# A change to a kernel

A Trainium2 kernel in raw Bass. Each change is traced through the code before it is run; then its result is given, and at the end why.

## The inputs

From the reference program:

~~~python
D_MODEL = 1024
BATCH = 1
SEQ = 256
DEPTH = 2
N_MIXERS = 2
N_HEADS = 16
HEAD_DIM = D_MODEL // N_HEADS
BLOCK_Q = 128
POOL_WINDOWS = (2, 4, 8, 16)
N_POOL_GROUPS = len(POOL_WINDOWS)
POOL_GROUP = D_MODEL // N_POOL_GROUPS
D_FF = 2816
PLE_DIM = 256
EPS = 1e-6
N_MIXERS_2 = 3
HEAD_DIM_2 = 64
N_HEADS_2 = D_MODEL // HEAD_DIM_2
D_FF_2 = 4 * D_MODEL
ROPE_THETA = 10000.0
NORM_EPS = 1e-6
NEG_INF = -1e30
NSA_KV_GROUPS = 4
NSA_CMP_LEN = 32
NSA_CMP_STRIDE = 16
NSA_CMP_HIDDEN = 4 * HEAD_DIM_2
NSA_SEL_LEN = 64
NSA_TOP_N = 16
NSA_WINDOW = 512
NSA_SEL_QBLOCK = 32
NSA_FORCE_BONUS = 1000.0
FOX_QBLOCK = 128
SWA_KV_HEADS = 2
SWA_WINDOW = 128
BAND_QBLOCK = 128
N_LAYERS_A = len(range(0, DEPTH, N_MIXERS_2))
N_LAYERS_B = len(range(1, DEPTH, N_MIXERS_2))
N_LAYERS_C = len(range(2, DEPTH, N_MIXERS_2))
_drawn_inputs = setup_inputs
def setup_inputs(seed=0):
    out = dict(first_inputs(seed))
    for name, value in second_inputs(seed + 1).items():
        if name != "x":
            out[name + "_2"] = value
    return out
def setup_inputs(seed=0):
    import zlib
    import numpy as np
    out = dict(_drawn_inputs(seed))
    spreads = {}
    factors = {'q_norm': 4.208, 'k_norm': 4.619, 'norm_ple': 5.321}
    for name, (base, spread) in spreads.items():
        noise = np.random.default_rng([zlib.crc32(name.encode()), seed]).standard_normal(out[name].shape)
        drawn = base * np.exp(spread * noise) if base else spread * noise
        out[name] = jnp.asarray(drawn.astype(out[name].dtype))
    for name, factor in factors.items():
        out[name] = (out[name] * factor).astype(out[name].dtype)
    return out
~~~

## The kernel

This version passes the check below. Parts that the changes do not touch are left out, as marked.

~~~python
from contextlib import ExitStack
import numpy as np
import concourse.bass as bass
from concourse import mybir
P = 128
TOKENS, DM = 256, 1024
TT = TOKENS // P
KC = DM // P
HEADS, DH = 16, 64
PAIRS = HEADS // 2
SLOT_HEAD = (0, 2, 1, 3)
PAIRED_HALVES = [(0, False), (2, True), (3, True), (1, False), (2, False), (0, True), (3, False), (1, True)]
GROUPS = 4
HG = HEADS // GROUPS
# ... lines 15 to 26 left out
NWIN = GROUPS * NCMP
# ... lines 28 to 31 left out
QSCALE = DH ** -0.5
NEG = -1e30
UNIT = 2048
RAW, RING = 3, 6
# ... lines 36 to 59 left out
QT, KT = 6144, 8192
# ... lines 61 to 63 left out
NSA_WIN = 3072
NSA_K, NSA_V = NSA_WIN, NSA_WIN + 960
NSA_DUP = 9216
# ... lines 67 to 73 left out
NSA_ROUND = [("slc", 0), ("win", 0), ("cmp", None), ("slc", 1), ("win", 1)]
NSA_JOBS = 4 * len(NSA_ROUND)
# ... lines 76 to 83 left out
        self.sem = ctx.enter_context(nc.semaphore(name))
        self.free = free
        self.seen = {}
    def due(self, who, step=1, turn=None):
# ... lines 88 to 94 left out
        self.i, self.each, self.units = i, each, units
def network_kernel(nc, stream, x_in, consts_in, cols_in, p_in, count_in, table_in, out):
# ... lines 97 to 107 left out
    with ctx:
# ... lines 109 to 116 left out
        w_hi, w_lo = sb("w_hi", RING * UNIT, f32r), sb("w_lo", RING * UNIT, f32r)
        hT = sb("hT", 2 * KC * TOKENS + HGAP + MOVE, f32r)
        raw = sb("raw", RAW * UNIT)
# ... lines 120 to 134 left out
        ps = ctx.enter_context(nc.psum_tensor("ps", [P, 8 * 512], f32))
        def bank(b, a=0, n=512):
            return ps[:, b * 512 + a:b * 512 + a + n]
        def at(off, n):
            return arena[:, off:off + n]
        def f(ap):
            return ap.bitcast(f32)
        NST = [(at(0, 1024), at(3584, 512)), (at(ACT_AT, 1024), at(KT + 512, 512))]
        LOGS = sil[:, 0:1024], spare[:, 0:512]
        LOGW = [(at(2048, 1024), at(3072, 512)), (at(QT, 1024), at(KT, 512)),
                (at(1024, 1024), at(QT + 1024, 512)), (at(KT + 1024, 1024), at(QT + 1536, 512))]
# ... lines 146 to 150 left out
        QS = [sil[:, 0:512], sil[:, 512:1024]]
        GATES_T, HIDC = at(NSA_TURNED + 768, TOKENS), at(NSA_WIN + 256, 2 * CMP_HID)
        HIDK, HIDV = at(NSA_WIN + 768, 256), at(ACT_AT, 1024)
# ... lines 154 to 198 left out
        def unit_cols(t, u, a, n):
            s = (u % RING) * UNIT
            return t[:, s + a:s + a + n]
# ... lines 202 to 214 left out
        raw_in = [S(f"raw_in{r}") for r in range(RAW)]
        hi_done, lo_done, unit_used = S("hi_done"), S("lo_done"), S("unit_used")
# ... lines 217 to 238 left out
        cos_done, rot_full, rope_done, dup_full, dup_act, taken, nsa_v = (
            S("cos_done"), S("rot_full"), S("rope_done"), S("dup_full"), S("dup_act"), S("taken"), S("nsa_v"))
# ... lines 241 to 243 left out
        hidc_ready, cmp_full, cmp_kv = S("hidc_ready"), S("cmp_full"), S("cmp_kv")
# ... lines 245 to 249 left out
        split = {"act": 0, "dve": 0}
# ... lines 251 to 256 left out
        def _(sp):
            view = stream.rearrange("(n r) p c -> n r p c", r=RAW)
            def first(r):
                sp.dma_start(raw[:, r * UNIT:(r + 1) * UNIT], view[0, r]).then_inc(raw_in[r].sem, 16)
            def piece(k):
                r, a = divmod(k, 4)
                sig = raw_in[r] if a == 3 else piece_in[k]
                sp.dma_start(raw[:, r * UNIT + a * 512:r * UNIT + (a + 1) * 512], view[0, r, :, a * 512:(a + 1) * 512]).then_inc(sig.sem, 16)
# ... lines 265 to 274 left out
            with sp.Fori(1, units_total // RAW) as n:
                for r in range(RAW):
                    sp.wait_ge(lo_done.sem, n * RAW + (r - RAW + 1))
                    sp.dma_start(raw[:, r * UNIT:(r + 1) * UNIT], view[n, r]).then_inc(raw_in[r].sem, 16)
# ... lines 279 to 283 left out
        def _(pe):
            me = "pe"
            def unit_ready(u, t=None):
                pe.wait_ge(lo_done.sem, u + 1 + (t.i * t.units if t else 0))
            def three(dst, a_hi, a_lo, b_hi, b_lo, start, stop, begun=None):
                mm = nc.tensor.matmul(dst, a_hi, b_hi, start=start, stop=False, skip_group_check=True)
                if begun:
                    mm.then_inc(begun.sem, 1)
                nc.tensor.matmul(dst, a_hi, b_lo, start=False, stop=False, skip_group_check=True)
                return nc.tensor.matmul(dst, a_lo, b_hi, start=False, stop=stop, skip_group_check=True)
            def columns(us, fresh=False, mid={}, own=None, before={}):
# ... lines 295 to 302 left out
                for k in range(KC):
# ... lines 304 to 311 left out
                    for tok in range(TT):
                        if k == 0 and tok in before:
                            pe.wait_ge(*before[tok])
                        mm = three(bank(banks[tok]), lhs(hT_hi, k, tok), lhs(hT_lo, k, tok), unit_cols(w_hi, u, a, 512),
                                   unit_cols(w_lo, u, a, 512), k == 0, k == KC - 1)
                        if (k, tok) == (KC - 1, 0):
                            mm.then_inc(proj_full.sem, 1)
                    if k % per == per - 1:
                        mm.then_inc(unit_used.sem, 1)
            def tile3(dst, u, a, b_hi, b_lo, start, stop):
                return three(dst, unit_cols(w_hi, u, a, P), unit_cols(w_lo, u, a, P), b_hi, b_lo, start, stop)
            def half(b0, m):
                return bank(b0 + m // 2, (m % 2) * TOKENS, TOKENS)
            def up(us, b0, tiles, full, fresh, t=None, mid={}, h=(hT_hi, hT_lo)):
                per = KC // len(us)
                for k in range(KC):
                    if k in mid:
                        mid[k]()
                    u = us[k // per]
                    if k % per == 0:
                        unit_ready(u, t)
# ... lines 333 to 354 left out
            def project_rows(u, k, hi, lo, mid={}, banks=range(4)):
                for b in banks:
# ... lines 357 to 362 left out
                    mm = three(out_bank(b), hi[:, tok * P:(tok + 1) * P], lo[:, tok * P:(tok + 1) * P], unit_cols(w_hi, v, a, 512),
                               unit_cols(w_lo, v, a, 512), k == 0, k == KC - 1, unit_used if (k, b) == (KC - 1, 3) else None)
# ... lines 365 to 368 left out
            def turn_rows():
                for tok, copied in enumerate((copied_act, copied_dve)):
                    pe.wait_ge(*rows_copied.due(me))
                    pe.wait_ge(*copied.due(me))
                    for c in range(KC):
                        mm = nc.tensor.matmul(turned_bank(c)[:, tok * P:(tok + 1) * P], at(tok * DM + c * P, P), ROOTS[tok],
                                              start=True, stop=True, skip_group_check=True)
# ... lines 376 to 379 left out
            def spread(b):
                pe.wait_ge(*rstd_ready.due(me))
                for tok in range(TT):
                    mm = nc.tensor.matmul(bank(b, TOKENS + tok * P, P), rstd[:, tok:tok + 1].broadcast_to((P, P)), ident, start=True, stop=True, skip_group_check=True)
                mm.then_inc(rstd_full.sem, 1)
            def sums(s):
# ... lines 386 to 391 left out
                for tok in range(TT):
                    mm = nc.tensor.matmul(bank(7, tok * P, P), at(SQUARES + tok * P, P), K("ones").broadcast_to((P, P)), start=tok == 0, stop=True, skip_group_check=True)
# ... lines 394 to 409 left out
            def down_tiles(u, h, banks, first=False, last=False):
                for b in banks:
                    for c in range(HC):
                        mm = three(out_bank(b), lhs(hid_hi, h + c, b % 2), lhs(hid_lo, h + c, b % 2), unit_cols(w_hi, u, c * DM + b // 2 * 512, 512),
                                   unit_cols(w_lo, u, c * DM + b // 2 * 512, 512), first and c == 0, last and c == HC - 1)
# ... lines 415 to 429 left out
            def ffn(s, u0):
                def up_rows(us, b0, fresh, t, mid):
                    for k in range(KC):
# ... lines 433 to 444 left out
                        for tok in range(TT):
                            mm = three(bank(b0 + tok), lhs(hT_hi, k, tok), lhs(hT_lo, k, tok), unit_cols(w_hi, u, a, 512), unit_cols(w_lo, u, a, 512),
# ... lines 447 to 618 left out
            def fox(s, u0):
# ... lines 620 to 687 left out
                def weighted(g):
# ... lines 689 to 696 left out
                    for pair in range(HG // 2):
                        for tile in range(TT):
                            for j in (2 * pair, 2 * pair + 1):
# ... lines 700 to 702 left out
                                if tile == 0:
                                    nc.tensor.matmul(ps[r:r + DH, o:o + TOKENS], v, tA[:, s * 256:(s + 1) * 256], start=pair == 0, stop=False, skip_group_check=True)
                                else:
                                    mm = nc.tensor.matmul(ps[r:r + DH, o + P:o + TOKENS], v, tB[:, s * P:(s + 1) * P], start=False, stop=True, skip_group_check=True)
# ... lines 707 to 745 left out
            def nsa(s, u0):
                h_hi, h_lo = hT_of(s)
                heads_before = hT_ready.seen[me] + KC
                def q_of(h, a):
                    return arena[rows_of(h), QT + (h // (2 * HG) * HG + h % HG // 2 * 2 + h // HG % 2) * TOKENS + a:][:, 0:P]
# ... lines 751 to 763 left out
                def values(i, b, mid={}):
                    u = u0 + i
                    unit_ready(u)
                    for k in range(KC):
                        if k in mid:
                            mid[k]()
                        for m in range(2):
                            mm = three(half(b, m), lhs(h_hi, k, m), lhs(h_lo, k, m), unit_cols(w_hi, u, k * 256, 256),
                                       unit_cols(w_lo, u, k * 256, 256), k == 0 and m == 0, k == KC - 1)
                    mm.then_inc(unit_used.sem, 1)
                def compress_weights(i, b, kv, mid={}):
                    pe.wait_ge(*win_ready.due(me))
                    for j in range(CMP_LEN // 2):
# ... lines 777 to 782 left out
                        mm = three(bank(b, 0, CMP_HID)[0:WINP], hid_hi[:, w:w + WINP], hid_lo[:, w:w + WINP], unit_cols(w_hi, u, a, CMP_HID),
                                   unit_cols(w_lo, u, a, CMP_HID), j == 0, j == CMP_LEN // 2 - 1)
                        if j % 8 == 7:
                            mm.then_inc(unit_used.sem, 1)
                def rot(n, b):
                    pe.wait_ge(taken.sem, {1: 1, 2: 3, 3: 4, 4: 5, 5: 6, 6: 7, 7: 8}[n])
                    nc.tensor.matmul(bank(b), table("swap"), QS[(n - 1) % 2], start=True, stop=True).then_inc(rot_full.sem, 1)
# ... lines 790 to 792 left out
                def duplicate(off):
                    for g in range(GROUPS):
                        mm = nc.tensor.matmul(bank(4 + g // 2, (g % 2) * TOKENS, TOKENS), table("dup", (g % 2) * P, P),
                                              at(off + (g // 2) * TOKENS, TOKENS), start=True, stop=True, skip_group_check=True)
# ... lines 797 to 801 left out
                def duplicate_keys():
                    pe.wait_ge(rope_done.sem, 1)
# ... lines 804 to 810 left out
                def scores(n):
                    thread, g, br, pair = nsa_job(n)
                    a = 2 * thread
                    pe.wait_ge(rope_done.sem, {0: 3, 1: 4, 2: 5, 3: 5, 4: 5, 5: 6, 6: 6}.get(n // 2, 7))
                    if br == "cmp":
                        pe.wait_ge(cmp_kv.sem, 1)
                        for qt in range(TT):
                            for j in range(HG):
                                mm = nc.tensor.matmul(bank(a + j % 2, (qt * 2 + j // 2) * CPAD, CPAD), q_of(HG * g + j, qt * P), cmp_keys(HG * g + j), start=True, stop=True, skip_group_check=True)
# ... lines 820 to 824 left out
                    for r in range(2):
                        nc.tensor.matmul(bank(a + r, 0, 256), q_of(h + r, P), k_of(br, h + r, 256), start=True, stop=False, skip_group_check=True)
                    for r in range(2):
                        nc.tensor.matmul(bank(a + r, 256, P), q_of(h + r, 0), k_of(br, h + r, P), start=False, stop=False, skip_group_check=True)
                    mask = MASK_M.unsqueeze(1).broadcast_to((P, 2, P))
                    for r in range(2):
                        mm = nc.tensor.matmul(bank(a + r, P, 256).rearrange("p (t k) -> p t k", t=TT), IDENT_M, mask, start=False, stop=True, skip_group_check=True)
# ... lines 832 to 847 left out
                def weighted(n, then=None):
# ... lines 849 to 857 left out
                    else:
                        pe.wait_ge(rope_done.sem, 4)
                    tA, tB = turned_of(n)
                    o = 7 * 512 + thread * TOKENS
                    for r in range(2):
                        h = HG * g + 2 * pair + r
                        rows = slice(DH * r, DH * r + DH)
                        nc.tensor.matmul(ps[rows, o:o + TOKENS], v_of(br, h, 0), tA[:, r * 256:(r + 1) * 256], start=br == "slc" and thread == 0, stop=False, skip_group_check=True)
                        nc.tensor.matmul(ps[rows, o + P:o + TOKENS], v_of(br, h, 1), tB[:, r * P:(r + 1) * P], start=False, stop=False, skip_group_check=True)
                def weighted_cmp(first, pair):
                    for thread in range(2):
                        g = first + thread
                        mm = nc.tensor.matmul(bank(7, thread * TOKENS, TOKENS), CMP_V[:, g * 256 + pair * P:g * 256 + (pair + 1) * P], cmp_turned(thread),
                                              start=False, stop=True, skip_group_check=True)
# ... lines 872 to 878 left out
                def compress():
                    pe.wait_ge(*hid_cmp.due(me))
                    pe.wait_ge(*hidcV_ready.due(me))
                    for hf in range(2):
                        for fc in range(2):
                            nc.tensor.matmul(ps[DH * hf:DH * hf + DH, 5 * 512:5 * 512 + P], C("cmp_w2", fc * DH, DH), HIDK[:, fc * P:(fc + 1) * P],
                                             start=fc == 0, stop=fc == 1, skip_group_check=True)
                    for g in range(GROUPS):
                        for fc in range(2):
                            mm = nc.tensor.matmul(bank(5, P + g * DH, DH), HIDV[:, fc * 512 + g * P:fc * 512 + (g + 1) * P], C("cmp_w2", 128 + fc * DH, DH),
                                                  start=fc == 0, stop=fc == 1, skip_group_check=True)
                    mm.then_inc(cmp_full.sem, 1)
                def piece(k, b):
                    pe.wait_ge(hT_ready.sem, heads_before + k // 4 * 2 + k % 2 + 1)
                    if (k, b) == (0, 0):
                        pe.wait_ge(rope_done.sem, 7)
                        pe.wait_ge(cmp_kv.sem, 1)
                    v, tok = u0 + 15 + 2 * (k // 4) + b // 2, b % 2
                    unit_ready(v)
                    mm = three(out_of("nsa", b), lhs(hT_hi, k, tok), lhs(hT_lo, k, tok), unit_cols(w_hi, v, k % 4 * 512, 512), unit_cols(w_lo, v, k % 4 * 512, 512),
                               k == 0, k == KC - 1)
                    if (k, b) in ((3, 1), (KC - 1, 3)):
                        mm.then_inc(unit_used.sem, 1)
                    elif (k, b) == (3, 3):
                        mm.then_inc(unit_used.sem, 2)
                    elif k == KC - 1:
                        mm.then_inc(acc_full.sem, 1)
                def steady(n, fill=()):
                    transposed(n)
                    for k, b in fill:
                        piece(k, b)
                    weighted(n, n + 2 if n + 2 < NSA_JOBS else None)
# ... lines 911 to 938 left out
                compress_weights(10, 5, 1, {3: lambda: transposed(2), 10: lambda: weighted(2), 11: lambda: transposed(3)})
                pe.wait_ge(nsa_v.sem, 1)
                unit(12, 6, {4: lambda: weighted(3), 6: turn_hidden})
                pe.wait_ge(nsa_v.sem, 2)
                unit(13, 4, {1: lambda: rot(5, 6), 4: compress})
                pe.wait_ge(rope_done.sem, 5)
                unit(14, 6, {0: lambda: scores(4), 1: lambda: scores(5), 2: lambda: rot(6, 4), 5: lambda: transposed(4), 6: lambda: next_scores(6), 7: lambda: transposed(5)})
                next_scores(7)
                weighted_cmp(0, 0)
                rot(7, 6)
                steady(6, ((0, 0), (0, 2), (0, 1)))
                steady(7, ((2, 0),))
                steady(8, ((2, 2),))
                steady(9, ((2, 1),))
                weighted_cmp(0, 1)
                steady(10, ((1, 0), (1, 2)))
                steady(11, ((1, 1),))
                steady(12, ((3, 0), (3, 2)))
                steady(13, ((3, 1),))
                for n in (14, 15):
                    transposed(n)
                    next_scores(n + 2)
                weighted_cmp(2, 0)
                steady(16, ((4, 0), (4, 2)))
                steady(17, ((4, 1),))
                steady(18, ((6, 0), (6, 2)))
                steady(19, ((6, 1),))
# ... lines 966 to 975 left out
            def pool(s, u0):
# ... lines 977 to 984 left out
                for c in range(KC):
# ... lines 986 to 988 left out
                    for tt in range(TT):
                        rhs = unit_cols(w_hi, ub, (tt * 4 + c // 2) * TOKENS, TOKENS)
                        dst = bank(c // 2, (c % 2) * TOKENS, TOKENS)
                        nc.tensor.matmul(dst, pool_u(mixed_hid[0], mixed_h[0], c // 4, tt, c % 4 * P, P), rhs, start=tt == 0, stop=False, skip_group_check=True)
                        mm = nc.tensor.matmul(dst, pool_u(mixed_hid[1], mixed_h[1], c // 4, tt, c % 4 * P, P), rhs, start=False, stop=tt == 1, skip_group_check=True)
# ... lines 994 to 1023 left out
        def _(act):
            me = "act"
            def split_to(n, t=None):
                n = min(n, units_total)
                while split[me] < n:
                    u = split[me]
                    split[me] += 1
                    more = t.i * t.units if t else 0
                    act.wait_ge(raw_in[u % RAW].sem, 16 * (u // RAW + 1) + (t.i * (16 * t.units // RAW) if t else 0))
                    if u >= RING:
                        act.wait_ge(unit_used.sem, u - RING + 1 + more)
                    r = u % RAW
                    nc.scalar.activation(unit_cols(w_hi, u, 0, UNIT), raw[:, r * UNIT:(r + 1) * UNIT], ACT.Copy).then_inc(hi_done.sem, 1)
# ... lines 1037 to 1039 left out
            def piece_high(k):
                r, a = divmod(k, 4)
                act.wait_ge((raw_in[r] if a == 3 else piece_in[k]).sem, 16)
                ins = nc.scalar.activation(unit_cols(w_hi, r, a * 512, 512), raw[:, r * UNIT + a * 512:r * UNIT + (a + 1) * 512], ACT.Copy)
                if a == 3:
                    ins.then_inc(hi_done.sem, 1)
                    split[me] += 1
# ... lines 1047 to 1075 left out
            def ffn(s, u0):
# ... lines 1077 to 1105 left out
                split[me] += 3 * 6
                u += 24
                one(FFN_BLOCKS - 1, u)
            def mlp(s, u0):
# ... lines 1110 to 1128 left out
                split[me] += 2 * MLP_TURN * (MLP_TURNS - 1)
                u += 2 * MLP_TURN * MLP_TURNS
                one(MLP_BLOCKS - 1, u + 1, u + 6, free=u + 2)
            def evacuate(dst, parts=1, own=None):
# ... lines 1133 to 1135 left out
                nc.scalar.activation(dst, src if parts == 1 else src.rearrange("p (s d) -> p s d", s=parts), ACT.Copy, scale=rstd[:, 0:1]).then_inc(proj_free[0].sem, 1)
# ... lines 1137 to 1139 left out
            def stick(s, u0):
# ... lines 1141 to 1144 left out
                def queries(i):
                    for half in range(2):
                        act.wait_ge(*qk_full.due(me))
                        nc.scalar.activation(at(i * DM + QT + half * 512, 512), bank(6 - 3 * i + half), ACT.Copy, scale=q_gain8).then_inc(tr_act.sem, 1)
# ... lines 1149 to 1272 left out
            def nsa(s, u0):
                def copy_duplicates(kv):
                    for b in range(2):
                        act.wait_ge(*dup_full.due(me))
                        src = bank(4 + b).rearrange("p (g t) -> p g t", g=2)
                        dst = at(NSA_DUP + kv * 1024 + b * 512, 512).rearrange("p (g t) -> p g t", g=2)
                        nc.scalar.activation(dst[0:DH], src[0:DH], ACT.Copy)
                        nc.scalar.activation(dst[DH:P, :, 0:TOKENS - 1], src[DH:P, :, 1:TOKENS], ACT.Copy).then_inc(dup_act.sem, 1)
# ... lines 1281 to 1319 left out
                def copy_turned(n):
                    thread, g, br, pair = nsa_job(n)
                    act.wait_ge(*t_full.due(me))
                    if br == "cmp":
                        nc.scalar.activation(cmp_turned(thread), bank(2 * thread, 256, 256), ACT.Copy).then_inc(tA_done.sem, 1)
                    else:
                        nc.scalar.activation(turned_of(n)[0], bank(2 * thread), ACT.Copy).then_inc(tA_done.sem, 1)
# ... lines 1327 to 1357 left out
                copy_turned(0)
# ... lines 1359 to 1362 left out
                copy_turned(1)
# ... lines 1364 to 1366 left out
                copy_turned(2)
                exponentials(3)
                split_to(u0 + 15)
                copy_turned(3)
                hidden_exp(1)
                split_to(u0 + 16)
                hidden_keys()
                split_to(u0 + 18)
                exponentials(4)
                exponentials(5)
                copy_turned(4)
                copy_turned(5)
                exponentials(6)
                heads_high(0)
                exponentials(7)
                copy_turned(6)
                split_to(u0 + 20)
                exponentials_first(8)
                copy_turned(7)
                exponentials_second(8)
                scale(8)
                exponentials_first(9)
                copy_turned(8)
                exponentials_second(9)
                scale(9)
                exponentials_first(10)
                copy_turned(9)
# ... lines 1394 to 1397 left out
                copy_turned(10)
# ... lines 1399 to 1401 left out
                copy_turned(11)
                exponentials_second(12)
                scale(12)
                exponentials_first(13)
                copy_turned(12)
                exponentials_second(13)
                scale(13)
                copy_turned(13)
                exponentials(14)
                copy_turned(14)
                exponentials(15)
                copy_turned(15)
                exponentials(16)
                scale(16)
                heads_high(2)
                exponentials_first(17)
                copy_turned(16)
                exponentials_second(17)
                scale(17)
                exponentials_first(18)
                copy_turned(17)
# ... lines 1423 to 1425 left out
                copy_turned(18)
                exponentials_second(19)
                scale(19)
                copy_turned(19)
# ... lines 1430 to 1457 left out
            nc.scalar.activation(q_gain8, C("q_gain"), ACT.Copy, scale=QSCALE).then_inc(proj_free[0].sem, 3)
# ... lines 1459 to 1477 left out
        def _(dve):
            me = "dve"
            def split_to(n, t=None):
                n = min(n, units_total)
                while split[me] < n:
                    u = split[me]
                    split[me] += 1
                    dve.wait_ge(hi_done.sem, u + 1 + (t.i * t.units if t else 0))
                    r = u % RAW
                    nc.vector.tensor_tensor(unit_cols(w_lo, u, 0, UNIT), raw[:, r * UNIT:(r + 1) * UNIT], f(unit_cols(w_hi, u, 0, UNIT)),
                                            ALU.subtract).then_inc(lo_done.sem, 1)
# ... lines 1489 to 1491 left out
            def piece_low(k):
                r, a = divmod(k, 4)
                if a == 3:
                    dve.wait_ge(hi_done.sem, r + 1)
                else:
                    dve.wait_ge(*piece_hi.due(me))
                ins = nc.vector.tensor_tensor(unit_cols(w_lo, r, a * 512, 512), raw[:, r * UNIT + a * 512:r * UNIT + (a + 1) * 512],
                                              f(unit_cols(w_hi, r, a * 512, 512)), ALU.subtract)
                if a == 3:
                    ins.then_inc(lo_done.sem, 1)
                    split[me] += 1
                else:
                    ins.then_inc(piece_lo.sem, 1)
            def low(s, first, n=2):
                for c in range(first, first + n):
                    dve.wait_ge(*hT_hi_done.due(me))
                    nc.vector.scalar_tensor_tensor(chunk(hT_of(s)[1], c), xs(c), C("gains", s * KC + c, 1), f(chunk(hT_of(s)[0], c)), ALU.mult, ALU.subtract).then_inc(hT_ready.sem, 1)
# ... lines 1509 to 1521 left out
            def by_token(n):
                return R.unsqueeze(1).broadcast_to((P, n, TOKENS))
            def chunked(ap):
                return ap.rearrange("p (c t) -> p c t", t=TOKENS)
            def times_rstd(dst, src, scale=None):
                if scale is None:
                    return nc.vector.tensor_tensor(chunked(dst), chunked(src), by_token(2), ALU.mult)
                return nc.vector.scalar_tensor_tensor(chunked(dst), chunked(src), scale, by_token(2), ALU.mult, ALU.mult)
            def ffn(s, u0):
                def one(j, u, t=None):
# ... lines 1532 to 1545 left out
                    nc.vector.tensor_tensor(chunk(hid_of(s)[1], h, HC), bank(b0), f(chunk(hid_of(s)[0], h, HC)), ALU.subtract).then_inc(hid_split.sem, 1)
# ... lines 1547 to 1561 left out
                split[me] += 3 * 6
# ... lines 1563 to 1566 left out
            def mlp(s, u0):
                second = at(ACT_AT + 512, 512)
                def one(j, ahead, t=None):
# ... lines 1570 to 1578 left out
                    nc.vector.tensor_tensor(chunk(hid_lo, h, HC), at(ACT_AT, 512), f(chunk(hid_hi, h, HC)), ALU.subtract).then_inc(hid_split.sem, 1)
# ... lines 1580 to 1594 left out
                split[me] += 2 * MLP_TURN * (MLP_TURNS - 1)
# ... lines 1596 to 1651 left out
            def evacuate(dst, done, parts=1, own=None):
# ... lines 1653 to 1657 left out
                nc.vector.tensor_scalar(dst, src, rstd[:, 1:2], None, ALU.mult).then_inc(proj_free[1].sem, 1)
# ... lines 1659 to 1665 left out
            def transposed_low(g, b=None):
                dve.wait_ge(*hT_hi_done.due(me))
                nc.vector.tensor_tensor(chunk(mixed_h[1], 2 * g, 2), bank(6 + g % 2 if b is None else b), f(chunk(mixed_h[0], 2 * g, 2)), ALU.subtract).then_inc(hT_ready.sem, 1)
            def stick(s, u0):
# ... lines 1670 to 1676 left out
                def normed_heads(off):
                    rows = at(off, DM).rearrange("p (a d) -> p a d", d=DH)
                    dve.wait_ge(*rstdq_ready.due(me))
                    nc.vector.tensor_tensor(rows, rows, rstdq.unsqueeze(2).broadcast_to((P, HEADS, DH)), ALU.mult).then_inc(qn_ready.sem, 1)
# ... lines 1681 to 1685 left out
                def log_sigmoid(n):
                    dve.wait_ge(*nst_raw.due(me))
                    for z, l in zip(LOGW[n], LOGS):
                        ins = nc.vector.scalar_tensor_tensor(z, z, 0.0, l, ALU.min, ALU.subtract)
# ... lines 1690 to 1740 left out
            def slots(ap):
                return ap.rearrange("p (pair odd) -> p odd pair", odd=2).unsqueeze(3)
            def fox(s, u0):
                def columns_taken(i):
                    g, part = divmod(i, 3)
                    dve.wait_ge(unit_used.sem, u0 + 2 + i)
                    times_rstd(at((QT, KT)[part] + g * 512, 512), bank(4 + i % 4 if i else 1), None if part else QSCALE).then_inc(qk_taken.sem, 1)
# ... lines 1748 to 1756 left out
                def weights():
# ... lines 1758 to 1761 left out
                    nc.vector.tensor_tensor(A, A, slots(coefs[:, HG:2 * HG]).broadcast_to((P, 2, 2, 2 * P)), ALU.mult).then_inc(pA_ready.sem, 1)
# ... lines 1763 to 1765 left out
                def heads_low(g):
                    dve.wait_ge(*hT_hi_done.due(me))
                    nc.vector.tensor_tensor(heads_chunk(hid_lo, hT_lo, 2 * g, 2), HEADS_1 if g == 1 else bank(3), f(heads_chunk(hid_hi, hT_hi, 2 * g, 2)), ALU.subtract).then_inc(hT_ready.sem, 1)
# ... lines 1769 to 1776 left out
                step(nc.vector.scalar_tensor_tensor(LOGF, LOGF, 0.0, LOG1P, ALU.min, ALU.subtract))
                nc.vector.tensor_tensor_scan(MINUS_C, K("ones").broadcast_to((P, TOKENS)), LOGF, 0.0, ALU.mult, ALU.subtract).then_inc(c_ready.sem, 1)
# ... lines 1779 to 1782 left out
                nc.vector.tensor_tensor(FORGET[lower], MINUS_C[lower], f(FORGET[lower]), ALU.subtract).then_inc(forget_split.sem, 1)
# ... lines 1784 to 1816 left out
            def nsa(s, u0):
                gates = at(GATES, 96).rearrange("p (t h x) -> p t h x", t=TT, x=3)
                cmp_rows = TT * HG
                def take(used, b, dst, scale=None):
                    dve.wait_ge(unit_used.sem, used)
                    times_rstd(dst, bank(b), scale).then_inc(taken.sem, 1)
                def rope(n, b, dst):
                    dve.wait_ge(*rot_full.due(me))
                    dve.wait_ge(*cos_done.due(me))
                    q = QS[(n - 1) % 2]
                    x = q.rearrange("p (c t) -> p c t", c=2)
                    step(nc.vector.tensor_tensor(x, bank(b).rearrange("p (c t) -> p c t", c=2),
                                                 table("sin").unsqueeze(1).broadcast_to((P, 2, TOKENS)), ALU.mult))
                    nc.vector.tensor_tensor(dst, dst, q, ALU.add).then_inc(rope_done.sem, 1)
                def windows(kv):
                    dve.wait_ge(*dup_act.due(me, 2))
                    hf = CMP_LEN // 2
                    pos = C("cmp_pos", kv * hf, hf).unsqueeze(2).unsqueeze(3).broadcast_to((P, hf, GROUPS, NCMP))
                    src = at(NSA_DUP + kv * 1024, 1024).rearrange("p (g b j) -> p j g b", g=GROUPS, j=CMP_STRIDE)[:, 0:CMP_STRIDE:2]
                    dst = at(NSA_WIN + kv * 16 * NWIN, 16 * NWIN).rearrange("p (j g b) -> p j g b", j=hf, g=GROUPS)
                    q = hf // 2
                    nc.vector.tensor_tensor(dst[:, 0:q], src[:, :, :, 0:NCMP], pos[:, 0:q], ALU.add)
                    nc.vector.tensor_tensor(dst[:, q:hf], src[:, :, :, 1:NCMP + 1], pos[:, q:hf], ALU.add).then_inc(win_tmp.sem, 1)
                def low_windows(kv):
                    dve.wait_ge(*win_hi.due(me))
                    nc.vector.tensor_tensor(hid_lo[:, 0:NWIN * 16], at(NSA_WIN + kv * NWIN * 16, NWIN * 16), f(hid_hi[:, 0:NWIN * 16]), ALU.subtract).then_inc(win_ready.sem, 1)
                def maxima(n):
                    thread, g, br, pair = nsa_job(n)
                    a, c = 2 * thread, 4 * thread
                    dve.wait_ge(*s_full.due(me))
                    if br == "cmp":
                        S = exps(n)[0][:, 0:256]
                        m3 = K("cmp_mask").rearrange("p (t c) -> p t c", t=TT)
                        for qt in range(TT):
                            ins = nc.vector.tensor_tensor(S[:, qt * P:(qt + 1) * P].rearrange("p (r j c) -> p r j c", r=2, j=2),
                                                          two_banks(a)[:, :, qt * 2 * CPAD:(qt + 1) * 2 * CPAD].rearrange("p r (j c) -> p r j c", j=2),
                                                          m3[:, qt:qt + 1, :].unsqueeze(1).broadcast_to((P, 2, 2, CPAD)), ALU.add)
# ... lines 1854 to 1857 left out
                        nc.vector.tensor_tensor(rows, rows, m.unsqueeze(2).broadcast_to((P, cmp_rows, CPAD)), ALU.add).then_inc(max_ready.sem, 1)
# ... lines 1859 to 1872 left out
                def weights_second(n):
# ... lines 1874 to 1877 left out
                    if br == "cmp":
# ... lines 1879 to 1885 left out
                        step(nc.vector.tensor_tensor(c3, c3, K("cmp_valid").unsqueeze(2).broadcast_to((P, TT, HG)), ALU.mult))
                        nc.vector.tensor_tensor(rows, rows, coef.unsqueeze(2).broadcast_to((P, cmp_rows, CPAD)), ALU.mult).then_inc(pA_ready.sem, 1)
# ... lines 1888 to 1893 left out
                    nc.vector.tensor_tensor(A, A, coefs[:, c + 2:c + 4].unsqueeze(2).broadcast_to((P, 2, 2 * P)), ALU.mult).then_inc(pA_ready.sem, 1)
# ... lines 1895 to 1898 left out
                def copy_turned(n):
                    dve.wait_ge(*t_full.due(me))
                    nc.vector.tensor_copy(turned_of(n)[1], bank(2 * nsa_job(n)[0] + 1, 0, 256)).then_inc(tB_done.sem, 1)
                def heads_low(q):
                    dve.wait_ge(*hT_hi_done.due(me))
                    nc.vector.tensor_tensor(pair_of_chunks(hT_lo, q), bank(7).rearrange("p (a t) -> p a t", a=2), f(pair_of_chunks(hT_hi, q)), ALU.subtract).then_inc(hT_ready.sem, 1)
# ... lines 1905 to 1914 left out
                def hidden_values():
                    dve.wait_ge(*hid_cmp.due(me))
                    dve.wait_ge(*zeros_ready.due(me, 2))
                    for fc in range(2):
                        dst = HIDV[:, fc * 512:(fc + 1) * 512].rearrange("p (g r c) -> p g r c", g=GROUPS, r=HG)
                        ins = nc.vector.tensor_copy(dst[:, :, :, 0:NCMP], bank(5, 128 + fc * 64, NWIN).rearrange("p (g c) -> p g c", g=GROUPS).unsqueeze(2).broadcast_to((P, GROUPS, HG, NCMP)))
                    ins.then_inc(hidcV_ready.sem, 1)
                def compressed():
# ... lines 1923 to 1925 left out
                    for r in range(2):
                        for j in range(2):
                            ins = nc.vector.tensor_scalar(CMP_V.rearrange("p (s t j r d) -> p s t j r d", s=2, t=2, j=2, r=2)[:, :, :, j, r],
                                                          by_group[:, :, r].unsqueeze(2).broadcast_to((P, 2, 2, DH)), K("head_block", 2 * r + j, 1), None, ALU.mult)
                    ins.then_inc(cmp_kv.sem, 1)
# ... lines 1931 to 1933 left out
                take(u0 + 1, 0, QS[0])
                take(u0 + 2, 1, at(NSA_V, 512))
                take(u0 + 3, 2, QS[1])
                split_to(u0 + 6)
                dve.wait_ge(row_in.sem, 64)
                rope(1, 0, at(NSA_K, 512))
                split_to(u0 + 7)
                rope(2, 2, at(KT, 512))
                dve.wait_ge(rope_done.sem, 1)
                take(u0 + 4, 3, QS[0], QSCALE)
# ... lines 1944 to 1946 left out
                rope(3, 3, at(QT, 512))
# ... lines 1948 to 1953 left out
                dve.wait_ge(rope_done.sem, 2)
                take(u0 + 6, 7, QS[1])
# ... lines 1956 to 1960 left out
                rope(4, 7, at(KT + 512, 512))
                split_to(u0 + 10)
                copy_turned(0)
                split_to(u0 + 11)
                maxima(2)
                copy_turned(1)
# ... lines 1967 to 1971 left out
                copy_turned(2)
                weights(3)
                split_to(u0 + 13)
                copy_turned(3)
# ... lines 1976 to 1978 left out
                dve.wait_ge(rope_done.sem, 3)
                take(u0 + 13, 6, QS[0], QSCALE)
                split_to(u0 + 15)
                rope(5, 6, at(QT + 512, 512))
                compressed()
                dve.wait_ge(rope_done.sem, 4)
                take(u0 + 14, 4, QS[1], QSCALE)
                split_to(u0 + 16)
                maxima(4)
                maxima(5)
                weights(4)
                weights(5)
                rope(6, 4, at(QT + 1024, 512))
                t_full.due(me, 2)
                maxima(6)
                split_to(u0 + 17)
                dve.wait_ge(rope_done.sem, 5)
                take(u0 + 15, 6, QS[0], QSCALE)
                weights(6)
                heads_low(0)
                maxima(7)
                rope(7, 6, at(QT + 1536, 512))
                split_to(u0 + 18)
                copy_turned(6)
                split_to(u0 + 19)
                weights(7)
                maxima(8)
                copy_turned(7)
                weights_first(8)
                weights_second(8)
                maxima(9)
                copy_turned(8)
                weights_first(9)
                weights_second(9)
                maxima(10)
                copy_turned(9)
                weights_first(10)
                weights_second(10)
                maxima(11)
                heads_low(1)
                copy_turned(10)
                weights_first(11)
                weights_second(11)
                maxima(12)
                copy_turned(11)
                weights_first(12)
                weights_second(12)
                maxima(13)
                copy_turned(12)
                weights_first(13)
                weights_second(13)
                maxima(14)
                copy_turned(13)
                weights(14)
                maxima(15)
                weights(15)
                t_full.due(me, 2)
                maxima(16)
                weights_first(16)
                weights_second(16)
                maxima(17)
                heads_low(2)
                copy_turned(16)
                weights_first(17)
                weights_second(17)
                maxima(18)
                copy_turned(17)
# ... lines 2046 to 2048 left out
                copy_turned(18)
                weights_first(19)
                weights_second(19)
                copy_turned(19)
                heads_low(3)
                split_to(u0 + 21)
            def pool(s, u0):
# ... lines 2056 to 2058 left out
                for b in range(2):
                    b0 = 2 * (blocks_done[me] % 3)
                    blocks_done[me] += 1
                    for tok in range(TT):
                        dve.wait_ge(*u_hi_done.due(me))
                        nc.vector.scalar_tensor_tensor(pool_u(mixed_hid[1], mixed_h[1], b, tok, 0, 512), bank(b0 + tok), rstd[:, tok:tok + 1],
                                                       f(pool_u(mixed_hid[0], mixed_h[0], b, tok, 0, 512)), ALU.mult, ALU.subtract).then_inc(proj_free[tok].sem, 1)
                    if b == 0:
                        split_to(u0 + 8)
                def pooled_low(g):
                    dve.wait_ge(*hT_hi_done.due(me))
                    nc.vector.tensor_tensor(pooled_chunk(mixed_hid[1], mixed_h[1], g, 0, 2), at(2048 + g * 512, 512), f(pooled_chunk(mixed_hid[0], mixed_h[0], g, 0, 2)),
                                            ALU.subtract).then_inc(hT_ready.sem, 1)
                dve.wait_ge(*row_in.due(me, 16))
                for b in range(4):
# ... lines 2074 to 2077 left out
                    inv = at(7168 + b * TOKENS, TOKENS).unsqueeze(1).broadcast_to((P, 2, TOKENS))
# ... lines 2079 to 2106 left out
            for s, ((kind, n), u0, nxt) in enumerate(zip(stages, starts, stages[1:] + [("", 0)])):
                split_to(u0 + (5 if kind in ("stick", "pool") else 3))
                {"ffn": ffn, "mlp": mlp, "stick": stick, "ple": ple, "pool": pool, "nsa": nsa, "fox": fox}[kind](s, u0)
                if nxt[0] == "ple":
                    dve.wait_ge(*p_hi_done.due(me))
                    row_in.due(me, 16)
                    nc.vector.tensor_tensor(chunk(hid_lo, 0, 2), at(9216, 512), f(chunk(hid_hi, 0, 2)), ALU.subtract).then_inc(p_ready.sem, 1)
# ... lines 2114 to 2116 left out
        def _(pool):
# ... lines 2118 to 2121 left out
            def inverse_rms(sums, tmp, dst, n, width):
                step(nc.gpsimd.tensor_scalar(tmp, sums, 1.0 / width, EPS, ALU.mult, ALU.add))
                return nc.gpsimd.tensor_tensor(dst, tmp, nhalf[:, 0:n], ALU.pow)
# ... lines 2125 to 2140 left out
            def nsa():
                pool.dma_start(at(TABLE, NTABLE), table_in).then_inc(row_in.sem, 16)
                pool.wait_ge(row_in.sem, 64)
                def times_cos(n, done, dst):
                    pool.wait_ge(taken.sem, done)
                    nc.gpsimd.tensor_tensor(dst.rearrange("p (c t) -> p c t", c=2), QS[(n - 1) % 2].rearrange("p (c t) -> p c t", c=2),
                                            table("cos").unsqueeze(1).broadcast_to((P, 2, TOKENS)), ALU.mult).then_inc(cos_done.sem, 1)
                def first_tile_weights(n):
                    thread, g, br, pair = nsa_job(n)
                    if br == "cmp":
                        return
                    pool.wait_ge(*coef_ready.due(me))
                    B = exps(n)[1].rearrange("p (h k) -> p h k", h=2)
                    nc.gpsimd.tensor_tensor(B, B, coefs[:, 4 * thread:4 * thread + 2].unsqueeze(2).broadcast_to((P, 2, P)), ALU.mult).then_inc(pB_ready.sem, 1)
                times_cos(1, 1, at(NSA_K, 512))
                times_cos(2, 3, at(KT, 512))
                times_cos(3, 4, at(QT, 512))
                pool.wait_ge(win_tmp.sem, 1)
                nc.gpsimd.memset(HIDV, 0.0).then_inc(zeros_ready.sem, 1)
                times_cos(4, 5, at(KT + 512, 512))
                for n in range(4):
                    first_tile_weights(n)
                pool.wait_ge(win_ready.sem, 2)
                nc.gpsimd.memset(HIDK, 0.0).then_inc(zeros_ready.sem, 1)
                for i in range(3):
                    times_cos(5 + i, 6 + i, at(QT + 512 + i * 512, 512))
                for n in range(4, NSA_JOBS):
                    first_tile_weights(n)
            def fox_first_tile_weights():
                for _ in range(GROUPS):
                    pool.wait_ge(*coef_ready.due(me))
                    E = at(1024, 512).rearrange("p (o a k) -> p o a k", o=2, a=2)
                    c = coefs[:, 0:HG].rearrange("p (pair odd) -> p odd pair", odd=2)
                    nc.gpsimd.tensor_tensor(E, E, c.unsqueeze(3).broadcast_to((P, 2, 2, P)), ALU.mult).then_inc(pB_ready.sem, 1)
            pool.wait_ge(proj_free[1].sem, 3)
            layer, before = 0, ""
# ... lines 2177 to 2219 left out
def as_units(a):
    n = -(-a.shape[1] // UNIT)
    if a.shape[1] != n * UNIT:
        a = np.concatenate([a, np.zeros((P, n * UNIT - a.shape[1]), a.dtype)], axis=1)
    return [a[:, i * UNIT:(i + 1) * UNIT] for i in range(n)]
def interleave(up, down):
    out = list(up[0])
# ... lines 2227 to 2298 left out
def kernel(**inputs):
# ... lines 2300 to 2313 left out
    q, kc, vc, ks, vs, kw, vw = np.split(w[:, :2560], [1024 + 256 * i for i in range(6)], axis=1)
# ... lines 2315 to 2332 left out
    arrays = {
# ... lines 2334 to 2338 left out
        "counts": np.ascontiguousarray(np.broadcast_to(counts.reshape(1, -1), (P, 4 * TOKENS))),
# ... lines 2340 to 2347 left out
~~~

## The check

Each version is built for the chip and then run in the instruction-level simulator with its race detector on. The run must end, and the outputs must be finite and agree with the reference within bounds. A version can fail by a data race, a semaphore race, a deadlock, NaN or inf, wrong values, a read of memory that it has not written, or a refusal by the build. The simulator fills memory that was never written with NaN and refuses most reads of bytes that still belong to an earlier tile.

## Change 1, to the kernel above

~~~diff
--- before.py
+++ after.py
@@ -319,7 +319,9 @@
                     if k % per == per - 1:
                         mm.then_inc(unit_used.sem, 1)
             def tile3(dst, u, a, b_hi, b_lo, start, stop):
-                return three(dst, unit_cols(w_hi, u, a, P), unit_cols(w_lo, u, a, P), b_hi, b_lo, start, stop)
+                both = bass.AP(b_hi.tensor, b_hi.offset, [list(b_hi.ap[0]), [b_lo.offset - b_hi.offset, 2], list(b_hi.ap[1])])
+                nc.tensor.matmul(dst, unit_cols(w_lo, u, a, P), b_hi, start=start, stop=False, skip_group_check=True)
+                return nc.tensor.matmul(dst.unsqueeze(1).broadcast_to((P, 2, TOKENS)), unit_cols(w_hi, u, a, P), both, start=False, stop=stop, skip_group_check=True)
             def half(b0, m):
                 return bank(b0 + m // 2, (m % 2) * TOKENS, TOKENS)
             def up(us, b0, tiles, full, fresh, t=None, mid={}, h=(hT_hi, hT_lo)):
~~~

### Trace

1. The diff has one hunk, in `tile3`.
   - It adds `both`, a hand-built moving operand of shape [P, 2, 256] running from `b_hi` to `b_lo`.
   - The first matmul becomes `w_lo` times `b_hi` and carries `start`.
   - The second is `w_hi` times `both`, carries `stop`, and writes `dst.unsqueeze(1).broadcast_to((P, 2, TOKENS))`.
   - Three matmuls become two. No semaphore, bank, buffer size or call site is altered.

2. Algebra. Before, `three(dst, a_hi, a_lo, b_hi, b_lo, ...)` gave hi·hi + hi·lo + lo·hi. Now the first matmul gives lo·hi. The second gives hi·hi for middle index 0 and hi·lo for index 1. If both indices accumulate on the same 256 columns, the three terms are the same and only the order of the fp32 sums differs.

3. Does the operand `both` address the right bytes? `b_hi.ap[0]` is the partition step, so dim 0 still steps one row, as the Trainium skill's SBUF page requires. The middle step is `b_lo.offset - b_hi.offset`, and the last dim is `b_hi.ap[1]`, [1, 256] for a plain chunk. This holds only if both halves lie in one tensor. The declaration `hT = sb("hT", 2 * KC * TOKENS + HGAP + MOVE, f32r)` holds 2·8·256 = 4096 columns plus a gap, which fits high and low parts together. With one base per part, the step for chunk 0 equals the step for chunk 7. The view lines and some callers of `tile3` are left out. The default `h=(hT_hi, hT_lo)` of `up` points to that tensor. The later step stays within the row, because `b_lo` lies in the same row of `hT`.

4. Sizes. The moving operand has 2·256 = 512 columns, exactly the TensorE limit. The output names 512 positions on 256 distinct fp32 words, 1 KiB. `half(b0, m)` gives offset (m % 2)·256, so m=0 covers columns 0–255 and m=1 covers 256–511 of a bank. No bank edge is crossed, and 2·256 matches the moving count.

5. Does moving `start` onto the low product disturb the written bits? For a first half with `start=True`, the bank's bits are cleared and columns 0–255 are overwritten with lo·hi and marked. For a neighbour half passed `start=False`, the bits of columns 256–511 are clear, so its first matmul overwrites and marks. The flag still falls on the first instruction of the same call, so the clearing moment relative to other halves does not move.

6. Does the doubled destination lose a term? The matmul has `start=False`, and every word was marked by the lo·hi matmul just before it. The Trainium skill's PSUM page says a matmul without the first flag adds where the bit is set, element by element. Columns stream one per cycle, and the two visits to a word are 256 columns apart. Word 0 takes hi·hi at column 0 and hi·lo at column 256; word 255 takes them at columns 255 and 511. By that rule both land. The skill gives no explicit case of one matmul naming a PSUM word twice; an evaluation that gathers old contents once would keep only lo·hi + hi·lo. Had `start` been on this instruction, hi·lo would have replaced hi·hi, but it is not.

7. Middle trip, k=3: the first matmul adds lo·hi to a marked word, then the second adds two terms. Last trip, k=7: `stop` is on the second matmul, which is the returned instruction. The PSUM page says the last flag has no effect.

8. Waits. `unit_ready` waits on `lo_done`, which DVE raises after reading `w_hi`, so both weight halves are complete. `low` raises `hT_ready` after writing the low chunk, so a caller that waited for it has both chunks. The old body read the same four operands with no wait between. Callers attach increments to the returned matmul; matmuls complete in program order by the TensorE page, so `unit_used` still covers every weight read.

9. Legality. The operands stay f32r in SBUF with fp32 output in PSUM, and all dims are static. The zero step lies in a later output dim, not the partition dim.

10. Weighing: dependencies, sizes and flags close. The riskiest access is the repeated destination of the second matmul. The line that closes it is `start=False` after a matmul that marked every word. The remaining danger is a lost hi·hi term, which would give finite wrong values. The forecast is a narrow pass.

Verdict before the run: it passes the check (chance of passing: 54 in 100).

### Result

The version was refused by the build.

~~~text
AssertionError: Matmult output 0 (ps): the access pattern [[4096, 128], [0, 2], [1, 256]] ([step, count] pairs, steps in elements) names some elements more than once. No semaphore wait can go between two writes of one instruction, and bass does not define which of them stays (an accumulating DMA loses additions). Name each element once, or split the instruction into several, each waiting for the one before to complete.
  line 466, in ffn: one(1, u0 + 2, mid={4: lambda: turn(0)} if s else {1: lambda: sums(s), 6: lambda: turn(0)})
  line 463, in one: down(s, u + 2, 0, j == 1, False, t, in_down)
  line 406, in down: mm = tile3(half(4, m), u, c * DM + m * P, chunk(high, h + c), chunk(rest, h + c),
  line 324, in tile3: return nc.tensor.matmul(dst.unsqueeze(1).broadcast_to((P, 2, TOKENS)), unit_cols(w_hi, u, a, P), both, start=False, stop=stop, skip_group_check=True)
~~~

## Why change 1 failed

Another version passed the same check. Against the failing version (the hunks that bear on the fault; 9 others are left out):

~~~diff
--- before.py
+++ after.py
@@ -319,9 +319,7 @@
                     if k % per == per - 1:
                         mm.then_inc(unit_used.sem, 1)
             def tile3(dst, u, a, b_hi, b_lo, start, stop):
-                both = bass.AP(b_hi.tensor, b_hi.offset, [list(b_hi.ap[0]), [b_lo.offset - b_hi.offset, 2], list(b_hi.ap[1])])
-                nc.tensor.matmul(dst, unit_cols(w_lo, u, a, P), b_hi, start=start, stop=False, skip_group_check=True)
-                return nc.tensor.matmul(dst.unsqueeze(1).broadcast_to((P, 2, TOKENS)), unit_cols(w_hi, u, a, P), both, start=False, stop=stop, skip_group_check=True)
+                return three(dst, unit_cols(w_hi, u, a, P), unit_cols(w_lo, u, a, P), b_hi, b_lo, start, stop)
             def half(b0, m):
                 return bank(b0 + m // 2, (m % 2) * TOKENS, TOKENS)
             def up(us, b0, tiles, full, fresh, t=None, mid={}, h=(hT_hi, hT_lo)):
~~~

The message rejects the second matmul of the new `tile3`: its output is `dst.unsqueeze(1).broadcast_to((P, 2, TOKENS))`. `dst` is a half bank of 256 columns, so the broadcast gives the pattern `[[4096, 128], [0, 2], [1, 256]]`. The 4096 is the row of `ps` (8·512 elements), and the `[0, 2]` is a step of zero taken twice. The instruction therefore writes 512 values into 256 words per partition, each word named twice.

The rule comes from the message: each element of an output may be named only once, because no semaphore wait can go between two writes of one instruction and the builder does not define which write stays. The assertion is raised while the kernel is traced, at the call `tile3(half(4, m), ...)` in `down` under `ffn`.

The PSUM page describes adding element by element where the written bit is set. The message refuses the pattern itself and names no accumulate flag.

The printed hunk of the other version restores `return three(dst, ...)`, three matmuls that each name the 256 columns once. That removes the repeated output, so it cures the fault and does not silence the check.

On a chip. The build refuses this version, so no program exists and nothing reaches a chip.

The trace in hindsight. Step 9 went wrong. It noted "The zero step lies in a later output dim, not the partition dim" and counted that as legal. Of that step it tested only the partition rule and never asked whether an output may name an element twice.

Step 6 came closest. It saw "the two visits to a word", then closed on "By that rule both land". A rule about a matmul adding to what earlier matmuls wrote was stretched to two writes inside one matmul. Step 10 named the right access but feared only a lost hi·hi term, so the refusal was never weighed.

The text of `dst.unsqueeze(1).broadcast_to((P, 2, TOKENS))` alone shows the zero step with count 2. The DMA page's row on a destination that names an element more than once, "e.g. a step of 0 with a count above 1", gives the same hazard for DMAs and was a cue to doubt it here. The algebra of step 2, the column count of 512 and bank arithmetic of step 4 and the flags of step 5 stand. Step 3 placed only `up`'s default operands in one tensor; the refused call passes `chunk(high, h + c)` and `chunk(rest, h + c)`, whose definitions are not printed.

To carry over. When a change broadcasts a matmul's output so that one instruction accumulates twice into the same words, check whether the output pattern has a zero step with a count above 1. The builder refuses such an output even with `start=False`.
